# A change to a kernel

A Trainium2 kernel in Tile for eight cores. Each change is traced through the code before it is run; then its result is given, and at the end why.

## The inputs

From the reference program:

~~~python
D_MODEL = 1024
BATCH = 1
SEQ = 512
DEPTH = 2
N_MIXERS = 2
ATTN_PAIRS = ((128, 1), (512, 4), (2048, 16))
N_ATTN_GROUPS = len(ATTN_PAIRS)
HEADS_PER_GROUP = 8
HEAD_DIM = D_MODEL // HEADS_PER_GROUP
ATTN_WIDTH = HEADS_PER_GROUP * HEAD_DIM
QKV_WIDTH = N_ATTN_GROUPS * 3 * ATTN_WIDTH
N_ALIBI_HEADS = N_ATTN_GROUPS * HEADS_PER_GROUP
Q_BLOCK = 128
POOL_WINDOWS = (2, 4, 8, 16)
POOL_GROUPS = len(POOL_WINDOWS)
POOL_GROUP_DIM = D_MODEL // POOL_GROUPS
D_FF = ((8 * D_MODEL + 3 * 256 - 1) // (3 * 256)) * 256
N_ATTN_LAYERS = (DEPTH + 1) // 2
N_POOL_LAYERS = DEPTH // 2
RMS_EPS = 1e-6
kernel_name = "dilated_attn_pool_hybrid_trunk"
_drawn_inputs = setup_float32
def setup_float32(seed: int = 0) -> dict:
    key = jax.random.key(0)
    ks = jax.random.split(key, 13)
    f32 = jnp.float32
    nA, nP = N_ATTN_LAYERS, N_POOL_LAYERS
    return {
        "x": jax.random.normal(ks[0], (BATCH, SEQ, D_MODEL), f32),
        "attn_norm": 1.0 + 0.02 * jax.random.normal(ks[1], (nA, D_MODEL), f32),
        "w_qkv": jax.random.normal(ks[2], (nA, D_MODEL, QKV_WIDTH), f32) * D_MODEL ** -0.5,
        "w_attn_out": jax.random.normal(ks[3], (nA, ATTN_WIDTH, D_MODEL), f32) * ATTN_WIDTH ** -0.5,
        "pool_norm": 1.0 + 0.02 * jax.random.normal(ks[4], (nP, D_MODEL), f32),
        "w_pool_in": jax.random.normal(ks[5], (nP, D_MODEL, D_MODEL), f32) * D_MODEL ** -0.5,
        "w_pool_group": jax.random.normal(ks[6], (nP, POOL_GROUPS, POOL_GROUP_DIM, POOL_GROUP_DIM), f32) * POOL_GROUP_DIM ** -0.5,
        "pool_scale": 0.5 + 0.1 * jax.random.normal(ks[7], (nP, D_MODEL), f32),
        "ffn_norm": 1.0 + 0.02 * jax.random.normal(ks[8], (DEPTH, D_MODEL), f32),
        "w_ffn_gate_up": jax.random.normal(ks[9], (DEPTH, D_MODEL, 2 * D_FF), f32) * D_MODEL ** -0.5,
        "w_ffn_down": jax.random.normal(ks[10], (DEPTH, D_FF, D_MODEL), f32) * D_FF ** -0.5,
        "final_norm": 1.0 + 0.02 * jax.random.normal(ks[11], (D_MODEL,), f32),
    }
def setup_float32(seed=0):
    import zlib
    import numpy as np
    out = dict(_drawn_inputs(seed))
    spreads = {}
    factors = {'attn_norm': 4.712, 'pool_norm': 7.691, 'ffn_norm': 2.917, 'final_norm': 2.83}
    for name, (base, spread) in spreads.items():
        noise = np.random.default_rng([zlib.crc32(name.encode()), seed]).standard_normal(out[name].shape)
        drawn = base * np.exp(spread * noise) if base else spread * noise
        out[name] = __import__('jax').numpy.asarray(drawn.astype(out[name].dtype))
    for name, factor in factors.items():
        out[name] = (out[name] * factor).astype(out[name].dtype)
    return out
def setup_inputs():
    return {k: jnp.asarray(v).astype(jnp.bfloat16) for k, v in setup_float32(0).items()}
~~~

## The kernel

This version passes the check below.

~~~python
import numpy as np
import ml_dtypes
import concourse.bass as bass
import concourse.tile as tile
from concourse import mybir
BF = mybir.dt.bfloat16
F32 = mybir.dt.float32
F32R = mybir.dt.float32r
ALU = mybir.AluOpType
ACTF = mybir.ActivationFunctionType
AX = mybir.AxisListType
GROUP = [list(range(8))]
CORES = ("core_a", "core_b", "hbm")
EPS = 1e-6
ENG = mybir.EngineType
NEG = -1.0e30
def input_shard_spec():
    return {
        "w_attn_out": (None, None, CORES),
        "w_ffn_down": (None, None, CORES),
        "ffn_norm": (None, CORES),
        "pool_norm": (None, CORES),
        "pool_scale": (None, CORES),
    }
def _token_order():
    s = np.arange(128)
    return 4 * (s % 32) + s // 32
def _tables():
    bf = ml_dtypes.bfloat16
    tok = _token_order()
    c_bf = np.eye(128, dtype=np.float32).astype(bf)
    slopes = np.exp2(-8.0 * np.arange(1, 25, dtype=np.float32) / 24).reshape(3, 8)
    sl = np.zeros((8, 128, 3), np.float32)
    for h in range(8):
        sl[h, :, :] = slopes[:, h][None, :]
    q = tok
    dist = np.full((128, 2, 4, 128), NEG, np.float32)
    for v in range(2):
        d = 128 + q[:, None] - q[None, :]
        dist[:, v, 1] = np.where(d <= 128, -d, NEG)
        d = q[:, None] - q[None, :]
        dist[:, v, 2] = np.where(d >= 0, -d, NEG)
        for slot, n in ((0, 2 + v), (3, v)):
            i = 32 * n + q // 4
            j = np.arange(64)
            dd = i[:, None] - j[None, :]
            dist[:, v, slot, 0:64] = np.where(dd >= 0, -4.0 * dd, NEG)
            same = (i[:, None] - j[None, :]) % 4 == 0
            dist[:, v, slot, 64:128] = np.where((dd >= 0) & same, -4.0 * dd, NEG)
    dist = dist.reshape(128, 1024).astype(bf)
    band = np.zeros((8, 128, 3, 128), np.float32)
    for core in range(8):
        w = (2, 4, 8, 16)[core // 2]
        for kind in range(3):
            off = 128 if kind == 2 else 0
            lag = off + q[None, :] - q[:, None]
            cnt = np.minimum(q + 1, w) if kind == 0 else np.full(128, w)
            mat = ((lag >= 0) & (lag < w)) / cnt[None, :].astype(np.float32)
            mat = mat - (lag == 0)
            band[core, :, kind, :] = mat
    band = band.astype(bf)
    sel = np.zeros((128, 260), np.float32)
    p = np.arange(128)
    for n in range(2):
        sel[:, 128 * n : 128 * n + 128] = (p[:, None] % 32 == p[None, :] % 32) & ((p[None, :] % 64) // 32 == n)
    sel[:, 256:260] = p[:, None] // 32 == np.arange(4)[None, :]
    return c_bf, sl, dist, band, sel
def kernel(tc, ins, outs):
    from contextlib import ExitStack
    nc = tc.nc
    pid = nc.partition_id()
    c_bf_np, sl_np, dist_np, band_np, sel_np = _tables()
    t_bf = nc.inline_tensor(c_bf_np, name="t_bf")
    t_sl = nc.inline_tensor(sl_np, name="t_sl")
    t_dist = nc.inline_tensor(dist_np, name="t_dist")
    t_sel = nc.inline_tensor(sel_np, name="t_sel")
    t_band = nc.inline_tensor(band_np, name="t_band")
    x_d = ins["x"][0]
    out_d = outs[0][0]
    wq_d = ins["w_qkv"][0].rearrange("(k p) (b c) -> p k b c", p=128, b=9)
    wo_d = ins["w_attn_out"][0].rearrange("(k p) c -> p k c", p=128)
    wpi_d = ins["w_pool_in"][0].rearrange("(k p) c -> p k c", p=128)
    wpg_d = ins["w_pool_group"][0].rearrange("g (k p) c -> p g k c", p=128)
    wgu_d = [ins["w_ffn_gate_up"][l].rearrange("(k p) (u c) -> p k u c", p=128, u=2) for l in range(2)]
    wd_d = [ins["w_ffn_down"][l].rearrange("(r i) c -> i r c", r=8) for l in range(2)]
    J_ROWS = (128, 128, 96)
    with ExitStack() as ctx:
        sb = ctx.enter_context(tc.sbuf_pool(name="sb", bufs=1))
        wk = ctx.enter_context(tc.sbuf_pool(name="wk", bufs=2))
        ps = ctx.enter_context(tc.psum_pool(name="ps", bufs=1))
        def bank(shape, dtype=F32, name="mm"):
            return ps.tile(shape, dtype, name=name, tag="mm", bufs=8)
        ident_b = sb.tile([128, 128], BF, name="ident_b")
        ident_f = sb.tile([128, 128], F32, name="ident_f")
        ones_r = sb.tile([128, 128], F32R, name="ones_r")
        ones_b = sb.tile([128, 256], BF, name="ones_b")
        sel = sb.tile([128, 260], F32, name="sel")
        slp = sb.tile([128, 3], F32, name="slp")
        dist = sb.tile([128, 2, 4, 128], BF, name="dist", tag="XD")
        bias = sb.tile([128, 2, 4, 128], F32, name="bias")
        band = sb.tile([128, 3, 128], BF, name="band")
        g_rows = sb.tile([8, 128], BF, name="g_rows")
        g_attn_f = sb.tile([128, 8], F32, name="g_attn_f")
        gv_b = sb.tile([128, 4], BF, name="gv_b")
        gv = sb.tile([128, 5], F32, name="gv")
        gfin = sb.tile([128, 128], BF, name="gfin")
        expo = sb.tile([128, 8], F32, name="expo")
        x_nat = [sb.tile([128, 1024], BF, name=f"x_nat{n}", tag=f"X{n}" if n else "weffx") for n in range(4)]
        x_own = sb.tile([128, 4, 128], BF, name="x_own")
        wf = {
            b: sb.tile([128, 8, 128], F32R, name=f"wf{b}", tag=f"W{2 * (b // 3) + b % 3}") for b in (0, 1, 3, 4, 6, 7)
        }
        wv = [sb.tile([128, 8, 128], BF, name=f"wv{g}") for g in range(3)]
        wo = sb.tile([128, 8, 128], BF, name="wo")
        wgu = [[[sb.tile([128, 4, 352], BF, name=f"wgu{l}{u}{a}", tag=f"W{2 * u + a}" if l else f"G{2 * u + a}") for a in range(2)] for u in range(2)] for l in range(2)]
        wd = [[sb.tile([128, 8, 128], BF, name=f"wd{l}{j}", tag=(f"W{4 + j}" if j < 2 else "D3") if l else f"D{j}") for j in range(3)] for l in range(2)]
        wpi = [sb.tile([128, 4, 256], BF, name=f"wpi{a}", tag="XD" if a else "X1") for a in range(2)]
        wpg = sb.tile([128, 2, 128], BF, name="wpg")
        xT = [sb.tile([128, 8, 256], BF, name=f"xT{h}") for h in range(2)]
        xTf = [sb.tile([128, 8, 256], F32R, name=f"xTf{h}") for h in range(2)]
        o_own = [sb.tile([128, 256], BF, name=f"o_own{h}") for h in range(2)]
        o_all = [sb.tile([128, 8, 256], BF, name=f"o_all{h}") for h in range(2)]
        res = [sb.tile([128, 512], F32, name=f"res{s}") for s in range(3)]
        resg = [sb.tile([128, 512], F32, name=f"resg{s}", tag="resg") for s in range(2)]
        xg = [[sb.tile([128, 256], BF, name=f"xg{s}{h}", tag=f"xg{s % 2}{h}") for h in range(2)] for s in range(3)]
        xa = [[sb.tile([128, 8, 256], BF, name=f"xa{s}{h}") for h in range(2)] for s in range(2)]
        xa.append(xa[0])
        ssc = [[sb.tile([128, 2], F32, name=f"ssc{s}{h}") for h in range(2)] for s in range(3)]
        ssa = [[sb.tile([128, 8, 2], F32, name=f"ssa{s}{h}") for h in range(2)] for s in range(3)]
        hT = [[[sb.tile([128, 256], BF, name=f"hT{l}{h}{j}", tag=f"hT{h}{j}") for j in range(3)] for h in range(2)] for l in range(2)]
        hA = [[[sb.tile([128, 8, 256], BF, name=f"hA{h}{j}") for j in range(3)] for h in range(2)]]
        hA.append(hA[0])
        fin = [sb.tile([128, 72], F32, name=f"fin{n}") for n in range(4)]
        fina = [sb.tile([128, 8, 72], F32, name=f"fina{n}") for n in range(4)]
        shared = [t[:] for t in o_all]
        for h in range(2):
            shared += [xa[s][h][:] for s in range(2)] + [ssa[s][h][:] for s in range(3)]
            shared += [hA[0][h][j][:] for j in range(3)]
        shared += [t[:] for t in fina]
        n_sems = 2 + 6 + 6 + 12 + 4
        cc = ctx.enter_context(tc.collective(replica_groups=GROUP, shared_outs=shared, sems=n_sems))
        ctx.enter_context(tc.manual_schedule(engines={ENG.PE, ENG.Activation, ENG.DVE, ENG.Pool, ENG.SP}))
        sem_it = iter(cc.sems)
        def gather(dst, src):
            sem = next(sem_it)
            inc = cc.remote_dma_broadcast_einops(dst, src, remote_sem=sem, repeat="R p f -> S p R f")
            cc.wait_inc(sem, inc, acquire=[dst])
        sent = {}
        st = {}
        def load_x(n):
            nc.sync.dma_start(
                out=x_nat[n][:], in_=x_d[128 * n : 128 * n + 128, :].rearrange("(i c) d -> c i d", c=4)
            )
        def load_wq(b):
            src = wq_d[:, :, b, bass.ds(pid * 128, 128)]
            if b % 3 == 2:
                nc.sync.dma_start(out=wv[b // 3][:], in_=src)
            else:
                st[b] = wk.tile([128, 8, 128], BF, name="wst", tag="y", bufs=4)
                nc.sync.dma_start(out=st[b][:], in_=src)
        def conv(b, eng=None, lo=0, hi=8):
            (eng or nc.gpsimd).tensor_copy(wf[b][:, lo:hi, :], st[b][:, lo:hi, :])
        def load_after(load, inst):
            tc.add_manual_dep(
                load.ins, inst.ins.name,
                mybir.DependencyInfo(mybir.DependencyClass.Sync, mybir.DependencyReason.DATA),
                reason="keeps the exchange ahead of the load",
            )
        def load_gu(l, u, a):
            return nc.sync.dma_start(
                out=wgu[l][u][a][:], in_=wgu_d[l][:, 4 * a : 4 * a + 4, u, bass.ds(pid * 352, 352)]
            )
        def load_down(l, j):
            rows = J_ROWS[j]
            return nc.sync.dma_start(out=wd[l][j][0:rows], in_=wd_d[l][128 * j : 128 * j + rows])
        load_x(0)
        load_x(1)
        nc.scalar.dma_start(out=ident_b[:], in_=t_bf[:, :])
        nc.scalar.dma_start(out=g_rows[:], in_=ins["attn_norm"][0].rearrange("(k p) -> k p", p=128))
        load_wq(0)
        load_wq(1)
        load_x(2)
        load_x(3)
        load_wq(3)
        load_wq(4)
        nc.vector.memset(ones_b[:], 1.0)
        nc.vector.tensor_copy(ones_r[:], ones_b[:, 0:128])
        nc.gpsimd.memset(expo[:], -0.5)
        nc.scalar.preload_act_table(ACTF.Exp)
        def warm(n):
            w = bank([128, 256])
            for _ in range(n):
                nc.tensor.matmul(w[:], lhsT=ones_b[:, 0:128], rhs=ones_b[:], start=True, stop=True)
        def rstd_cols(dst, sumsq, cols):
            t = wk.tile([128, 8], F32, name="rs_t")
            nc.vector.tensor_scalar(t[:, 0:cols], sumsq, 1.0 / 1024, EPS, ALU.mult, ALU.add)
            nc.gpsimd.tensor_tensor(dst, t[:, 0:cols], expo[:, 0:cols], ALU.pow)
        def rows_diag(rcol):
            dg = wk.tile([128, 2, 128], F32R, name="dg")
            for n in range(2):
                nc.vector.tensor_scalar(dg[:, n], ident_f[:], rcol[:, n : n + 1], None, ALU.mult)
            return dg
        def rows_mm(dst, dg):
            pr = bank([128, 256])
            nc.tensor.matmul(pr[:], lhsT=ones_r[:], rhs=dg[:].rearrange("p n t -> p (n t)"), start=True, stop=True)
            nc.scalar.copy(dst, pr[:])
        ss0 = sb.tile([128, 4], F32, name="ss0")
        r0 = sb.tile([128, 4], F32, name="r0")
        rb0 = [sb.tile([128, 256], F32, name=f"rb0{h}") for h in range(2)]
        rv12 = [sb.tile([128, 4], F32, name=f"rv12{h}") for h in range(2)]
        def x_square(n):
            junk = xT[n // 2][:, 4 * (n % 2) : 4 * (n % 2) + 4, :].rearrange("p k t -> p (k t)")
            nc.scalar.activation(junk, x_nat[n][:], ACTF.Square, accum_out=ss0[:, n : n + 1])
        def x_transpose(n, k_act):
            h, lo = n // 2, 128 * (n % 2)
            pt = bank([128, 8, 128], BF)
            for k in range(8):
                nc.tensor.transpose(pt[:, k, :], x_nat[n][:, 128 * k : 128 * k + 128], ident_b[:])
            nc.vector.tensor_tensor(
                xTf[h][:, 0:k_act, lo : lo + 128], pt[:, 0:k_act, :],
                g_attn_f[:, 0:k_act].unsqueeze(2).to_broadcast([128, k_act, 128]), ALU.mult,
            )
            for k in range(k_act, 8):
                nc.scalar.activation(xTf[h][:, k, lo : lo + 128], pt[:, k, :], ACTF.Copy, scale=g_attn_f[:, k : k + 1])
        def x_rstd(h):
            rstd_cols(r0[:, 2 * h : 2 * h + 2], ss0[:, 2 * h : 2 * h + 2], 2)
        def x_cast(h):
            nc.scalar.copy(xT[h][:], xTf[h][:].bitcast(F32))
        def v_masks(h):
            mk = wk.tile([128, 2, 4], F32, name="mk")
            for n in range(2):
                nc.vector.tensor_scalar(mk[:, n], sel[:, 256:260], r0[:, 2 * h + n : 2 * h + n + 1], None, ALU.mult)
            return mk
        def v_scales(h, mk):
            pv = bank([128, 4])
            for n in range(2):
                nc.tensor.matmul(pv[:], lhsT=sel[:, 128 * n : 128 * n + 128], rhs=mk[:, n], start=(n == 0), stop=(n == 1))
            nc.vector.tensor_copy(rv12[h][:], pv[:])
        qT = [[sb.tile([128, 256], F32R if g == 0 else F32, name=f"qT{g}{h}") for h in range(2)] for g in range(3)]
        kT = [[sb.tile([128, 256], F32R if g == 0 else F32, name=f"kT{g}{h}") for h in range(2)] for g in range(3)]
        v0 = [sb.tile([128, 2, 128], BF, name=f"v0{h}") for h in range(2)]
        v12 = [sb.tile([128, 4, 128], BF, name=f"v12{h}") for h in range(2)]
        def qk_mm(g, j, h):
            acc = bank([128, 256])
            w = wf[3 * g + j]
            for k in range(8):
                nc.tensor.matmul(acc[:], lhsT=w[:, k, :], rhs=xTf[h][:, k, :], start=(k == 0), stop=(k == 7))
            return acc
        def qk_evac(g, j, h, acc):
            if j == 0:
                nc.vector.scalar_tensor_tensor(qT[g][h][:], acc[:], 128.0 ** -0.5, rb0[h][:], ALU.mult, ALU.mult)
            else:
                nc.vector.tensor_tensor(kT[g][h][:], acc[:], rb0[h][:], ALU.mult)
        def qk(g, h):
            for j in range(2):
                qk_evac(g, j, h, qk_mm(g, j, h))
        def v_first(h):
            acc = bank([128, 2, 128])
            for n in range(2):
                for k in range(8):
                    nc.tensor.matmul(
                        acc[:, n, :], lhsT=xT[h][:, k, 128 * n : 128 * n + 128], rhs=wv[0][:, k, :],
                        start=(k == 0), stop=(k == 7),
                    )
            for n in range(2):
                nc.scalar.activation(v0[h][:, n, :], acc[:, n, :], ACTF.Copy, scale=r0[:, 2 * h + n : 2 * h + n + 1])
        def v_rest(h):
            acc = bank([128, 4, 128])
            for c in range(4):
                for k in range(8):
                    for g in (1, 2):
                        for n in range(2):
                            at = 64 * (g - 1) + 32 * n
                            nc.tensor.matmul(
                                acc[at : at + 32, c, :], lhsT=xT[h][:, k, 128 * n + 32 * c : 128 * n + 32 * c + 32],
                                rhs=wv[g][:, k, :], start=(k == 0), stop=(k == 7), tile_position=(0, at),
                            )
            nc.vector.tensor_tensor(
                v12[h][:], acc[:], rv12[h][:].unsqueeze(2).to_broadcast([128, 4, 128]), ALU.mult
            )
        def s_mm(n):
            h, lo = n // 2, 128 * (n % 2)
            first = {0: 2, 1: 1, 2: 0, 3: 0}[n]
            s = bank([128, 4, 128])
            q0 = qT[0][h][:, lo : lo + 128]
            if first <= 1:
                m = n - 1
                nc.tensor.matmul(
                    s[:, 1, :], lhsT=q0, rhs=kT[0][m // 2][:, 128 * (m % 2) : 128 * (m % 2) + 128], start=True, stop=True
                )
            nc.tensor.matmul(s[:, 2, :], lhsT=q0, rhs=kT[0][h][:, lo : lo + 128], start=True, stop=True)
            for slot, kh in ((3, h), (0, 0)):
                if slot == 0 and first > 0:
                    continue
                for g in (1, 2):
                    for c in range(4):
                        keys = kT[g][kh][:].rearrange("p (n c i) -> p n c i", n=2, c=4)[:, :, c, :]
                        nc.tensor.matmul(
                            s[32 * c : 32 * c + 32, slot, 64 * (g - 1) : 64 * g],
                            lhsT=qT[g][h][:, lo + 32 * c : lo + 32 * c + 32], rhs=keys, start=True, stop=True,
                            tile_position=(0, 32 * c),
                        )
            return s, slice(first, 4)
        def s_exp(n, s, sl):
            sneg = wk.tile([128, 4, 128], F32, name="sneg", tag="y", bufs=4)
            nmax = wk.tile([128, 1], F32, name="nmax")
            den = wk.tile([128, 1], F32, name="den")
            prob = wk.tile([128, 4, 128], BF, name="prob")
            nc.vector.tensor_tensor(sneg[:, sl, :], s[:, sl, :], bias[:, n % 2, sl, :], ALU.add)
            nc.vector.tensor_reduce(nmax[:], sneg[:, sl, :], AX.XY, ALU.max, negate=True)
            nc.scalar.activation(prob[:, sl, :], sneg[:, sl, :], ACTF.Exp, bias=nmax[:], accum_out=den[:])
            return prob, den, sl
        def s_norm(prob, den, sl):
            nc.vector.reciprocal(den[:], den[:])
            nc.vector.tensor_scalar(prob[:, sl, :], prob[:, sl, :], den[:], None, ALU.mult)
        def p_transpose(prob, den, sl):
            pt = bank([128, 4, 128], BF)
            pT = wk.tile([128, 4, 128], BF, name="pT")
            for t in range(sl.start, 4):
                nc.tensor.transpose(pt[:, t, :], prob[:, t, :], ident_b[:])
            nc.scalar.copy(pT[:, sl, :], pt[:, sl, :])
            return pT
        def pv_mm(n, o, pT, first):
            h, lo = n // 2, 128 * (n % 2)
            ops = [(o[:, lo : lo + 128], v0[h][:, n % 2, :], pT[:, 2, :])]
            if first <= 1:
                ops.append((o[:, lo : lo + 128], v0[(n - 1) // 2][:, (n - 1) % 2, :], pT[:, 1, :]))
            for slot, kh in ((3, h), (0, 0)):
                if slot == 0 and first > 0:
                    continue
                for c in range(4):
                    at = lo + 32 * c
                    ops.append((o[:, at : at + 32], v12[kh][:, c, :], pT[:, slot, 32 * c : 32 * c + 32]))
            for i, (dst, l, r) in enumerate(ops):
                nc.tensor.matmul(dst, lhsT=l, rhs=r, start=(i == 0), stop=(i == len(ops) - 1), skip_group_check=True)
        rcol = [[sb.tile([128, 2], F32, name=f"rcol{s}{h}") for h in range(2)] for s in range(3)]
        rrow = {
            (s, h): sb.tile([128, 256], F32, name=f"rrow{s}{h}", tag=f"rrow{h}") for s in (0, 2) for h in range(2)
        }
        def publish(s, h, acc):
            hs = slice(256 * h, 256 * h + 256)
            x_new = res[s][:, hs]
            if s == 0:
                xg_inst = nc.vector.tensor_scalar(xg[s][h][:], acc[:], gv[:, 0:1], None, ALU.mult)
            else:
                scale = gv[:, 1:2] if s == 1 else gv[:, 4:5]
                xg_inst = nc.vector.scalar_tensor_tensor(xg[s][h][:], acc[:], scale, resg[s - 1][:, hs], ALU.mult, ALU.add)
            sent[s, h] = xg_inst
            gather(xa[s][h][:], xg[s][h][:])
            if s == 0:
                nc.vector.tensor_copy(x_new, acc[:])
            elif s == 1:
                nc.vector.tensor_tensor(x_new, acc[:], res[0][:, hs], ALU.add)
            else:
                nc.vector.scalar_tensor_tensor(x_new, acc[:], gv[:, 3:4], res[1][:, hs], ALU.mult, ALU.add)
            sq = wk.tile([128, 256], BF, name="sq")
            nc.scalar.activation(sq[:], x_new, ACTF.Square)
            if s < 2:
                nc.scalar.activation(resg[s][:, hs], x_new, ACTF.Copy, scale=gv[:, s + 1 : s + 2])
            return sq
        def send_ss(s, h, sq):
            pc = bank([128, 2])
            for n in range(2):
                nc.tensor.matmul(pc[:, n : n + 1], lhsT=sq[:, 128 * n : 128 * n + 128], rhs=ones_b[:, 0:1], start=True, stop=True)
            nc.vector.tensor_copy(ssc[s][h][:], pc[:])
            gather(ssa[s][h][:], ssc[s][h][:])
        def stats(s, h):
            tot = wk.tile([128, 2], F32, name="tot")
            nc.vector.tensor_reduce(tot[:], ssa[s][h][:].rearrange("p r n -> p n r"), AX.X, ALU.add)
            rstd_cols(rcol[s][h][:], tot[:], 2)
        def w_out(h):
            acc = bank([128, 256])
            for n in range(2):
                nc.tensor.matmul(
                    acc[:, 128 * n : 128 * n + 128], lhsT=x_own[:, 2 * h + n, :], rhs=ident_b[:],
                    start=(n == 0), stop=False, skip_group_check=True,
                )
            for k in range(8):
                nc.tensor.matmul(acc[:], lhsT=wo[:, k, :], rhs=o_all[h][:, k, :], start=False, stop=(k == 7), skip_group_check=True)
            return acc
        def gu_mm(l, h, u, j):
            rows = J_ROWS[j]
            cs = slice(128 * j, 128 * j + rows)
            p = bank([128, 256])
            for k in range(8):
                nc.tensor.matmul(p[0:rows], lhsT=wgu[l][u][k // 4][:, k % 4, cs], rhs=xa[2 * l][h][:, k, :], start=(k == 0), stop=(k == 7))
            return p
        def gu_evac(l, h, j, pg, pu):
            rows = J_ROWS[j]
            r = rrow[2 * l, h]
            gn = wk.tile([128, 256], F32, name="gn")
            sg = wk.tile([128, 256], F32, name="sg")
            nc.vector.tensor_tensor(gn[0:rows], pg[0:rows], r[0:rows], ALU.mult)
            nc.scalar.activation(sg[0:rows], gn[0:rows], ACTF.Silu)
            nc.vector.tensor_tensor(sg[0:rows], sg[0:rows], r[0:rows], ALU.mult)
            sent[l, h, j] = nc.vector.tensor_tensor(hT[l][h][j][0:rows], pu[0:rows], sg[0:rows], ALU.mult)
            gather(hA[l][h][j][0:rows], hT[l][h][j][0:rows])
        def gate_up(l, h, mid, tail):
            pend = None
            for j in range(3):
                pg = gu_mm(l, h, 0, j)
                for f in mid.get(j, ()):
                    f()
                if pend:
                    gu_evac(l, h, *pend)
                pu = gu_mm(l, h, 1, j)
                pend = (j, pg, pu)
                if j > 0 or 1 not in mid:
                    gu_evac(l, h, *pend)
                    pend = None
                for f in tail.get(j, ()):
                    f()
        def down(l, h, between=()):
            acc = bank([128, 256])
            i = 0
            for j in range(3):
                rows = J_ROWS[j]
                for k in range(8):
                    nc.tensor.matmul(acc[:], lhsT=wd[l][j][0:rows, k, :], rhs=hA[l][h][j][0:rows, k, :], start=(i == 0), stop=(i == 23))
                    i += 1
                if j == 0:
                    for f in between:
                        f()
            return acc
        weff = sb.tile([128, 8, 128], BF, name="weff", tag="weffx")
        wpT = [sb.tile([128, 1024], BF, name=f"wpT{c}", tag=f"X{2 + c}") for c in range(2)]
        def fold_transpose(c):
            pt = bank([128, 8, 128], BF)
            for k in range(8):
                nc.tensor.transpose(pt[:, k, :], wpi[k // 4][:, k % 4, 128 * c : 128 * c + 128], ident_b[:])
            nc.scalar.copy(wpT[c][:].rearrange("p (k m) -> p k m", k=8), pt[:])
        def fold_mm(a):
            acc = bank([128, 4, 128])
            for k in range(4):
                for c in range(2):
                    kk = 4 * a + k
                    nc.tensor.matmul(acc[:, k, :], lhsT=wpT[c][:, 128 * kk : 128 * kk + 128], rhs=wpg[:, c, :], start=(c == 0), stop=(c == 1))
            nc.vector.tensor_copy(weff[:, 4 * a : 4 * a + 4, :], acc[:])
        vp = [sb.tile([128, 128], BF, name=f"vp{n}") for n in range(4)]
        def pool_in(h):
            accs = []
            for n in range(2):
                acc = bank([128, 128])
                for k in range(8):
                    nc.tensor.matmul(acc[:], lhsT=xa[1][h][:, k, 128 * n : 128 * n + 128], rhs=weff[:, k, :], start=(k == 0), stop=(k == 7))
                accs.append(acc)
            return accs
        def pool_band(h, accs):
            nc.vector.tensor_scalar(vp[2 * h][:], accs[0][:], rcol[1][h][:, 0:1], None, ALU.mult)
            nc.scalar.activation(vp[2 * h + 1][:], accs[1][:], ACTF.Copy, scale=rcol[1][h][:, 1:2])
            acc = bank([128, 256])
            for n in (2 * h, 2 * h + 1):
                lo = 128 * (n % 2)
                nc.tensor.matmul(acc[:, lo : lo + 128], lhsT=vp[n][:], rhs=band[:, 0 if n == 0 else 1, :], start=True, stop=(n == 0))
                if n > 0:
                    nc.tensor.matmul(acc[:, lo : lo + 128], lhsT=vp[n - 1][:], rhs=band[:, 2, :], start=False, stop=True)
            return acc
        def down_last(n):
            h, lo = n // 2, 128 * (n % 2)
            acc = bank([128, 128])
            nc.tensor.matmul(acc[:], lhsT=res[2][:, 128 * n : 128 * n + 128], rhs=ident_f[:], start=True, stop=False)
            i = 0
            for j in range(3):
                rows = J_ROWS[j]
                for k in range(8):
                    nc.tensor.matmul(acc[:], lhsT=hA[1][h][j][0:rows, k, lo : lo + 128], rhs=wd[1][j][0:rows, k, :], start=False, stop=(i == 23))
                    i += 1
            junk = wk.tile([128, 128], BF, name="junk2")
            nc.scalar.activation(junk[:], acc[:], ACTF.Square, accum_out=fin[n][:, 64:65])
            nc.vector.tensor_tensor(fin[n][:, 0:64].bitcast(BF), acc[:], gfin[:], ALU.mult)
            gather(fina[n][:, :, 0:65], fin[n][:, 0:65])
        def finish(n):
            tot = wk.tile([128, 1], F32, name="ftot")
            rf = wk.tile([128, 1], F32, name="frs")
            nc.vector.tensor_reduce(tot[:], fina[n][:, :, 64], AX.X, ALU.add)
            rstd_cols(rf[:], tot[:], 1)
            y = wk.tile([128, 8, 128], BF, name="y", tag="y", bufs=4)
            nc.vector.tensor_scalar(y[:], fina[n][:, :, 0:64].bitcast(BF), rf[:], None, ALU.mult)
            rows = out_d[128 * n : 128 * n + 128, :].rearrange("(i c) d -> c i d", c=4)
            nc.sync.dma_start(out=rows, in_=y[:].rearrange("p r f -> p (r f)"))
        grp = pid // 2
        load_wq(6)
        load_wq(7)
        nc.sync.dma_start(out=sel[:], in_=t_sel[:, :])
        nc.sync.dma_start(out=slp[:], in_=t_sl[bass.ds(pid, 1), :, :].squeeze(0))
        nc.sync.dma_start(out=dist[:].rearrange("p a b c -> p (a b c)"), in_=t_dist[:, :])
        load_wq(2)
        load_wq(5)
        load_wq(8)
        nc.sync.dma_start(out=wo[:], in_=wo_d)
        for n in range(4):
            nc.sync.dma_start(
                out=x_own[:, n, :],
                in_=x_d[128 * n : 128 * n + 128, bass.ds(pid * 128, 128)].rearrange("(i c) d -> c i d", c=4),
            )
        for i, nm in enumerate((("ffn_norm", 0), ("pool_norm", 0), ("ffn_norm", 1), ("pool_scale", 0))):
            nc.sync.dma_start(out=gv_b[:, i : i + 1], in_=ins[nm[0]][nm[1]].rearrange("(p o) -> p o", o=1))
        for a in range(2):
            for u in range(2):
                load_gu(0, u, a)
        load_down(0, 0)
        warm(16)
        pg8 = bank([128, 8], BF)
        nc.tensor.transpose(pg8[:], g_rows[:], ident_b[0:8, 0:8])
        nc.vector.tensor_copy(g_attn_f[:], pg8[:])
        nc.vector.tensor_copy(ident_f[:], ident_b[:])
        x_square(0)
        x_square(1)
        x_transpose(0, 5)
        x_rstd(0)
        conv(0, nc.vector, 0, 4)
        conv(0, None, 4, 8)
        x_transpose(1, 5)
        dg = rows_diag(r0[:, 0:2])
        warm(6)
        a0 = qk_mm(0, 0, 0)
        conv(1)
        x_transpose(2, 5)
        a1 = qk_mm(0, 1, 0)
        x_transpose(3, 5)
        rows_mm(rb0[0][:], dg)
        qk_evac(0, 0, 0, a0)
        qk_evac(0, 1, 0, a1)
        x_square(2)
        x_square(3)
        conv(3)
        b0 = qk_mm(0, 0, 1)
        conv(4)
        b1 = qk_mm(0, 1, 1)
        x_rstd(1)
        dg = rows_diag(r0[:, 2:4])
        qk(1, 0)
        x_cast(0)
        conv(6)
        conv(7)
        b2 = qk_mm(1, 0, 1)
        rows_mm(rb0[1][:], dg)
        b3 = qk_mm(1, 1, 1)
        qk_evac(0, 0, 1, b0)
        qk_evac(0, 1, 1, b1)
        qk_evac(1, 0, 1, b2)
        mk = [v_masks(h) for h in range(2)]
        nc.vector.tensor_scalar(bias[:, :, 1:3, :], dist[:, :, 1:3, :], slp[:, 0:1], None, ALU.mult)
        for v in range(2):
            nc.gpsimd.tensor_scalar(bias[:, v, 0:4:3, 0:64], dist[:, v, 0:4:3, 0:64], slp[:, 1:2], None, ALU.mult)
            nc.gpsimd.tensor_scalar(bias[:, v, 0:4:3, 64:128], dist[:, v, 0:4:3, 64:128], slp[:, 2:3], None, ALU.mult)
        qk_evac(1, 1, 1, b3)
        qk(2, 0)
        x_cast(1)
        v_scales(0, mk[0])
        v_scales(1, mk[1])
        s0 = s_mm(0)
        s1 = s_mm(1)
        p0 = s_exp(0, *s0)
        p1 = s_exp(1, *s1)
        v_first(0)
        s_norm(*p0)
        s_norm(*p1)
        v_rest(0)
        t0 = p_transpose(*p0)
        t1 = p_transpose(*p1)
        o = bank([128, 256])
        pv_mm(0, o, t0, 2)
        pv_mm(1, o, t1, 1)
        done_a = nc.vector.tensor_copy(o_own[0][:], o[:])
        gather(o_all[0][:], o_own[0][:])
        for j in (1, 2):
            load_after(load_down(0, j), done_a)
        qk(2, 1)
        s2 = s_mm(2)
        s3 = s_mm(3)
        nc.vector.tensor_copy(gv[:, 0:4], gv_b[:])
        nc.vector.tensor_tensor(gv[:, 4:5], gv[:, 2:3], gv[:, 3:4], ALU.mult)
        p2 = s_exp(2, *s2)
        wo_a = w_out(0)
        sq0 = publish(0, 0, wo_a)
        p3 = s_exp(3, *s3)
        for a in range(2):
            load_after(
                nc.sync.dma_start(out=wpi[a][:], in_=wpi_d[:, 4 * a : 4 * a + 4, bass.ds(grp * 256, 256)]),
                sent[0, 0],
            )
        nc.sync.dma_start(
            out=wpg[:], in_=wpg_d[:, bass.ds(grp, 1), :, bass.ds((pid % 2) * 128, 128)].squeeze(1)
        )
        v_first(1)
        send_ss(0, 0, sq0)
        s_norm(*p2)
        s_norm(*p3)
        v_rest(1)
        t2 = p_transpose(*p2)
        t3 = p_transpose(*p3)
        nc.scalar.preload_act_table(ACTF.Silu)
        o = bank([128, 256])
        pv_mm(2, o, t2, 0)
        pv_mm(3, o, t3, 0)
        done_b = nc.vector.tensor_copy(o_own[1][:], o[:])
        gather(o_all[1][:], o_own[1][:])
        for a in range(2):
            load_after(load_gu(1, a, 0), done_b)
        hold = {}
        def rows_prep(s, h):
            stats(s, h)
            hold[s, h] = rows_diag(rcol[s][h])
        def rows_put(s, h):
            return lambda: rows_mm(rrow[s, h][:], hold[s, h])
        def late_w_out():
            hold["sq"] = publish(0, 1, w_out(1))
            for a in range(2):
                load_after(load_gu(1, a, 1), sent[0, 1])
        rows_prep(0, 0)
        gate_up(
            0, 0, {1: [rows_put(0, 0), late_w_out], 2: [lambda: fold_transpose(0), lambda: fold_transpose(1)]},
            {1: [lambda: send_ss(0, 1, hold["sq"])]},
        )
        for j in range(2):
            load_after(load_down(1, j), sent[0, 0, 2])
        nc.sync.dma_start(out=band[:], in_=t_band[bass.ds(pid, 1), :, :, :].squeeze(0))
        rows_prep(0, 1)
        fold_mm(0)
        fold_mm(1)
        gate_up(0, 1, {1: [rows_put(0, 1)]}, {})
        load_after(load_down(1, 2), sent[0, 1, 0])
        nc.sync.dma_start(
            out=gfin[:], in_=ins["final_norm"][bass.ds(pid * 128, 128)].partition_broadcast(128)
        )
        sqa = publish(1, 0, down(0, 0))
        acc = down(0, 1, [lambda: send_ss(1, 0, sqa)])
        stats(1, 0)
        sqb = publish(1, 1, acc)
        pin = pool_in(0)
        send_ss(1, 1, sqb)
        sqa = publish(2, 0, pool_band(0, pin))
        stats(1, 1)
        pin = pool_in(1)
        send_ss(2, 0, sqa)
        sqb = publish(2, 1, pool_band(1, pin))
        rows_prep(2, 0)
        gate_up(
            1, 0, {0: [lambda: send_ss(2, 1, sqb)], 1: [rows_put(2, 0)], 2: [lambda: rows_prep(2, 1)]}, {}
        )
        gate_up(1, 1, {1: [rows_put(2, 1)]}, {})
        down_last(0)
        down_last(1)
        finish(0)
        down_last(2)
        finish(1)
        down_last(3)
        finish(2)
        finish(3)
~~~

## The check

Each version is built for the chip and then run in the instruction-level simulator with its race detector on. The run must end, and the outputs must be finite and agree with the reference within bounds. A version can fail by a data race, a semaphore race, a deadlock, NaN or inf, wrong values, a read of memory that it has not written, or a refusal by the build. The simulator fills memory that was never written with NaN and refuses most reads of bytes that still belong to an earlier tile. Tile gives a tile its slot at its first write; tiles of one tag take their slots in the order in which the code first writes them, while other ready work may be reordered; a deadlock over slots is found when the kernel is built.

## Change 1, to the kernel above

~~~diff
--- before.py
+++ after.py
@@ -3,6 +3,7 @@
 import concourse.bass as bass
 import concourse.tile as tile
 from concourse import mybir
+from concourse.masks import make_identity
 BF = mybir.dt.bfloat16
 F32 = mybir.dt.float32
 F32R = mybir.dt.float32r
@@ -28,7 +29,6 @@
 def _tables():
     bf = ml_dtypes.bfloat16
     tok = _token_order()
-    c_bf = np.eye(128, dtype=np.float32).astype(bf)
     slopes = np.exp2(-8.0 * np.arange(1, 25, dtype=np.float32) / 24).reshape(3, 8)
     sl = np.zeros((8, 128, 3), np.float32)
     for h in range(8):
@@ -64,13 +64,12 @@
     for n in range(2):
         sel[:, 128 * n : 128 * n + 128] = (p[:, None] % 32 == p[None, :] % 32) & ((p[None, :] % 64) // 32 == n)
     sel[:, 256:260] = p[:, None] // 32 == np.arange(4)[None, :]
-    return c_bf, sl, dist, band, sel
+    return sl, dist, band, sel
 def kernel(tc, ins, outs):
     from contextlib import ExitStack
     nc = tc.nc
     pid = nc.partition_id()
-    c_bf_np, sl_np, dist_np, band_np, sel_np = _tables()
-    t_bf = nc.inline_tensor(c_bf_np, name="t_bf")
+    sl_np, dist_np, band_np, sel_np = _tables()
     t_sl = nc.inline_tensor(sl_np, name="t_sl")
     t_dist = nc.inline_tensor(dist_np, name="t_dist")
     t_sel = nc.inline_tensor(sel_np, name="t_sel")
@@ -91,10 +90,11 @@
         def bank(shape, dtype=F32, name="mm"):
             return ps.tile(shape, dtype, name=name, tag="mm", bufs=8)
         ident_b = sb.tile([128, 128], BF, name="ident_b")
-        ident_f = sb.tile([128, 128], F32, name="ident_f")
+        ident_r = sb.tile([128, 128], F32R, name="ident_r")
+        ident_f = ident_r[:].bitcast(F32)
         ones_r = sb.tile([128, 128], F32R, name="ones_r")
         ones_b = sb.tile([128, 256], BF, name="ones_b")
-        sel = sb.tile([128, 260], F32, name="sel")
+        sel = sb.tile([128, 260], F32, name="sel", tag="rrow1")
         slp = sb.tile([128, 3], F32, name="slp")
         dist = sb.tile([128, 2, 4, 128], BF, name="dist", tag="XD")
         bias = sb.tile([128, 2, 4, 128], F32, name="bias")
@@ -120,23 +120,23 @@
         xTf = [sb.tile([128, 8, 256], F32R, name=f"xTf{h}") for h in range(2)]
         o_own = [sb.tile([128, 256], BF, name=f"o_own{h}") for h in range(2)]
         o_all = [sb.tile([128, 8, 256], BF, name=f"o_all{h}") for h in range(2)]
-        res = [sb.tile([128, 512], F32, name=f"res{s}") for s in range(3)]
+        res = [sb.tile([128, 512], F32R if s == 2 else F32, name=f"res{s}") for s in range(3)]
         resg = [sb.tile([128, 512], F32, name=f"resg{s}", tag="resg") for s in range(2)]
         xg = [[sb.tile([128, 256], BF, name=f"xg{s}{h}", tag=f"xg{s % 2}{h}") for h in range(2)] for s in range(3)]
         xa = [[sb.tile([128, 8, 256], BF, name=f"xa{s}{h}") for h in range(2)] for s in range(2)]
         xa.append(xa[0])
         ssc = [[sb.tile([128, 2], F32, name=f"ssc{s}{h}") for h in range(2)] for s in range(3)]
-        ssa = [[sb.tile([128, 8, 2], F32, name=f"ssa{s}{h}") for h in range(2)] for s in range(3)]
+        ssa = [[sb.tile([128, 9, 2], F32, name=f"ssa{s}{h}") for h in range(2)] for s in range(3)]
         hT = [[[sb.tile([128, 256], BF, name=f"hT{l}{h}{j}", tag=f"hT{h}{j}") for j in range(3)] for h in range(2)] for l in range(2)]
         hA = [[[sb.tile([128, 8, 256], BF, name=f"hA{h}{j}") for j in range(3)] for h in range(2)]]
         hA.append(hA[0])
-        fin = [sb.tile([128, 72], F32, name=f"fin{n}") for n in range(4)]
-        fina = [sb.tile([128, 8, 72], F32, name=f"fina{n}") for n in range(4)]
+        fin = [sb.tile([128, 65], F32, name=f"fin{n}") for n in range(4)]
+        fina = [sb.tile([128, 9, 65], F32, name=f"fina{n}") for n in range(4)]
         shared = [t[:] for t in o_all]
         for h in range(2):
-            shared += [xa[s][h][:] for s in range(2)] + [ssa[s][h][:] for s in range(3)]
+            shared += [xa[s][h][:] for s in range(2)] + [ssa[s][h][:, 0:8] for s in range(3)]
             shared += [hA[0][h][j][:] for j in range(3)]
-        shared += [t[:] for t in fina]
+        shared += [t[:, 0:8] for t in fina]
         n_sems = 2 + 6 + 6 + 12 + 4
         cc = ctx.enter_context(tc.collective(replica_groups=GROUP, shared_outs=shared, sems=n_sems))
         ctx.enter_context(tc.manual_schedule(engines={ENG.PE, ENG.Activation, ENG.DVE, ENG.Pool, ENG.SP}))
@@ -147,8 +147,8 @@
             cc.wait_inc(sem, inc, acquire=[dst])
         sent = {}
         st = {}
-        def load_x(n):
-            nc.sync.dma_start(
+        def load_x(n, eng):
+            eng.dma_start(
                 out=x_nat[n][:], in_=x_d[128 * n : 128 * n + 128, :].rearrange("(i c) d -> c i d", c=4)
             )
         def load_wq(b):
@@ -173,32 +173,35 @@
         def load_down(l, j):
             rows = J_ROWS[j]
             return nc.sync.dma_start(out=wd[l][j][0:rows], in_=wd_d[l][128 * j : 128 * j + rows])
-        load_x(0)
-        load_x(1)
-        nc.scalar.dma_start(out=ident_b[:], in_=t_bf[:, :])
+        load_x(0, nc.scalar)
+        load_x(1, nc.scalar)
+        make_identity(nc, ident_b[:])
         nc.scalar.dma_start(out=g_rows[:], in_=ins["attn_norm"][0].rearrange("(k p) -> k p", p=128))
         load_wq(0)
         load_wq(1)
-        load_x(2)
-        load_x(3)
+        load_x(2, nc.sync)
+        load_x(3, nc.sync)
         load_wq(3)
         load_wq(4)
         nc.vector.memset(ones_b[:], 1.0)
         nc.vector.tensor_copy(ones_r[:], ones_b[:, 0:128])
         nc.gpsimd.memset(expo[:], -0.5)
+        for h in range(2):
+            for s in range(3):
+                nc.gpsimd.memset(ssa[s][h][:, 8, :], EPS)
+        for n in range(4):
+            nc.gpsimd.memset(fina[n][:, 8, 64:65], EPS)
         nc.scalar.preload_act_table(ACTF.Exp)
         def warm(n):
             w = bank([128, 256])
             for _ in range(n):
                 nc.tensor.matmul(w[:], lhsT=ones_b[:, 0:128], rhs=ones_b[:], start=True, stop=True)
         def rstd_cols(dst, sumsq, cols):
-            t = wk.tile([128, 8], F32, name="rs_t")
-            nc.vector.tensor_scalar(t[:, 0:cols], sumsq, 1.0 / 1024, EPS, ALU.mult, ALU.add)
-            nc.gpsimd.tensor_tensor(dst, t[:, 0:cols], expo[:, 0:cols], ALU.pow)
+            nc.gpsimd.tensor_tensor(dst, sumsq, expo[:, 0:cols], ALU.pow)
         def rows_diag(rcol):
             dg = wk.tile([128, 2, 128], F32R, name="dg")
             for n in range(2):
-                nc.vector.tensor_scalar(dg[:, n], ident_f[:], rcol[:, n : n + 1], None, ALU.mult)
+                nc.vector.tensor_scalar(dg[:, n], ident_f, rcol[:, n : n + 1], None, ALU.mult)
             return dg
         def rows_mm(dst, dg):
             pr = bank([128, 256])
@@ -213,16 +216,20 @@
             nc.scalar.activation(junk, x_nat[n][:], ACTF.Square, accum_out=ss0[:, n : n + 1])
         def x_transpose(n, k_act):
             h, lo = n // 2, 128 * (n % 2)
-            pt = bank([128, 8, 128], BF)
+            pt = [bank([128, k_act, 128], BF), bank([128, 8 - k_act, 128], BF)]
             for k in range(8):
-                nc.tensor.transpose(pt[:, k, :], x_nat[n][:, 128 * k : 128 * k + 128], ident_b[:])
+                dst = pt[0][:, k, :] if k < k_act else pt[1][:, k - k_act, :]
+                nc.tensor.transpose(dst, x_nat[n][:, 128 * k : 128 * k + 128], ident_b[:])
             nc.vector.tensor_tensor(
-                xTf[h][:, 0:k_act, lo : lo + 128], pt[:, 0:k_act, :],
+                xTf[h][:, 0:k_act, lo : lo + 128], pt[0][:],
                 g_attn_f[:, 0:k_act].unsqueeze(2).to_broadcast([128, k_act, 128]), ALU.mult,
             )
             for k in range(k_act, 8):
-                nc.scalar.activation(xTf[h][:, k, lo : lo + 128], pt[:, k, :], ACTF.Copy, scale=g_attn_f[:, k : k + 1])
+                nc.scalar.activation(
+                    xTf[h][:, k, lo : lo + 128], pt[1][:, k - k_act, :], ACTF.Copy, scale=g_attn_f[:, k : k + 1]
+                )
         def x_rstd(h):
+            nc.vector.tensor_scalar(ss0[:, 2 * h : 2 * h + 2], ss0[:, 2 * h : 2 * h + 2], 1.0 / 1024, EPS, ALU.mult, ALU.add)
             rstd_cols(r0[:, 2 * h : 2 * h + 2], ss0[:, 2 * h : 2 * h + 2], 2)
         def x_cast(h):
             nc.scalar.copy(xT[h][:], xTf[h][:].bitcast(F32))
@@ -354,16 +361,16 @@
             else:
                 nc.vector.scalar_tensor_tensor(x_new, acc[:], gv[:, 3:4], res[1][:, hs], ALU.mult, ALU.add)
             sq = wk.tile([128, 256], BF, name="sq")
-            nc.scalar.activation(sq[:], x_new, ACTF.Square)
+            nc.scalar.activation(sq[:], x_new.bitcast(F32) if s == 2 else x_new, ACTF.Square)
             if s < 2:
-                nc.scalar.activation(resg[s][:, hs], x_new, ACTF.Copy, scale=gv[:, s + 1 : s + 2])
+                nc.gpsimd.tensor_scalar(resg[s][:, hs], x_new, gv[:, s + 1 : s + 2], None, ALU.mult)
             return sq
         def send_ss(s, h, sq):
             pc = bank([128, 2])
             for n in range(2):
                 nc.tensor.matmul(pc[:, n : n + 1], lhsT=sq[:, 128 * n : 128 * n + 128], rhs=ones_b[:, 0:1], start=True, stop=True)
-            nc.vector.tensor_copy(ssc[s][h][:], pc[:])
-            gather(ssa[s][h][:], ssc[s][h][:])
+            nc.vector.tensor_scalar(ssc[s][h][:], pc[:], 1.0 / 1024, None, ALU.mult)
+            gather(ssa[s][h][:, 0:8], ssc[s][h][:])
         def stats(s, h):
             tot = wk.tile([128, 2], F32, name="tot")
             nc.vector.tensor_reduce(tot[:], ssa[s][h][:].rearrange("p r n -> p n r"), AX.X, ALU.add)
@@ -418,7 +425,7 @@
                 for k in range(8):
                     nc.tensor.matmul(acc[:], lhsT=wd[l][j][0:rows, k, :], rhs=hA[l][h][j][0:rows, k, :], start=(i == 0), stop=(i == 23))
                     i += 1
-                if j == 0:
+                if j == 1:
                     for f in between:
                         f()
             return acc
@@ -445,9 +452,10 @@
                     nc.tensor.matmul(acc[:], lhsT=xa[1][h][:, k, 128 * n : 128 * n + 128], rhs=weff[:, k, :], start=(k == 0), stop=(k == 7))
                 accs.append(acc)
             return accs
-        def pool_band(h, accs):
+        def pool_scaled(h, accs):
             nc.vector.tensor_scalar(vp[2 * h][:], accs[0][:], rcol[1][h][:, 0:1], None, ALU.mult)
             nc.scalar.activation(vp[2 * h + 1][:], accs[1][:], ACTF.Copy, scale=rcol[1][h][:, 1:2])
+        def pool_band(h):
             acc = bank([128, 256])
             for n in (2 * h, 2 * h + 1):
                 lo = 128 * (n % 2)
@@ -458,7 +466,7 @@
         def down_last(n):
             h, lo = n // 2, 128 * (n % 2)
             acc = bank([128, 128])
-            nc.tensor.matmul(acc[:], lhsT=res[2][:, 128 * n : 128 * n + 128], rhs=ident_f[:], start=True, stop=False)
+            nc.tensor.matmul(acc[:], lhsT=res[2][:, 128 * n : 128 * n + 128], rhs=ident_r[:], start=True, stop=False)
             i = 0
             for j in range(3):
                 rows = J_ROWS[j]
@@ -466,16 +474,16 @@
                     nc.tensor.matmul(acc[:], lhsT=hA[1][h][j][0:rows, k, lo : lo + 128], rhs=wd[1][j][0:rows, k, :], start=False, stop=(i == 23))
                     i += 1
             junk = wk.tile([128, 128], BF, name="junk2")
-            nc.scalar.activation(junk[:], acc[:], ACTF.Square, accum_out=fin[n][:, 64:65])
+            nc.scalar.activation(junk[:], acc[:], ACTF.Square, scale=1.0 / 32, accum_out=fin[n][:, 64:65])
             nc.vector.tensor_tensor(fin[n][:, 0:64].bitcast(BF), acc[:], gfin[:], ALU.mult)
-            gather(fina[n][:, :, 0:65], fin[n][:, 0:65])
+            gather(fina[n][:, 0:8, 0:65], fin[n][:, 0:65])
         def finish(n):
             tot = wk.tile([128, 1], F32, name="ftot")
             rf = wk.tile([128, 1], F32, name="frs")
             nc.vector.tensor_reduce(tot[:], fina[n][:, :, 64], AX.X, ALU.add)
             rstd_cols(rf[:], tot[:], 1)
             y = wk.tile([128, 8, 128], BF, name="y", tag="y", bufs=4)
-            nc.vector.tensor_scalar(y[:], fina[n][:, :, 0:64].bitcast(BF), rf[:], None, ALU.mult)
+            nc.vector.tensor_scalar(y[:], fina[n][:, 0:8, 0:64].bitcast(BF), rf[:], None, ALU.mult)
             rows = out_d[128 * n : 128 * n + 128, :].rearrange("(i c) d -> c i d", c=4)
             nc.sync.dma_start(out=rows, in_=y[:].rearrange("p r f -> p (r f)"))
         grp = pid // 2
@@ -499,20 +507,20 @@
             for u in range(2):
                 load_gu(0, u, a)
         load_down(0, 0)
-        warm(16)
+        warm(11)
         pg8 = bank([128, 8], BF)
         nc.tensor.transpose(pg8[:], g_rows[:], ident_b[0:8, 0:8])
         nc.vector.tensor_copy(g_attn_f[:], pg8[:])
-        nc.vector.tensor_copy(ident_f[:], ident_b[:])
+        nc.vector.tensor_copy(ident_r[:], ident_b[:])
         x_square(0)
         x_square(1)
         x_transpose(0, 5)
+        conv(0, None, 4, 8)
         x_rstd(0)
+        x_transpose(1, 5)
         conv(0, nc.vector, 0, 4)
-        conv(0, None, 4, 8)
-        x_transpose(1, 5)
         dg = rows_diag(r0[:, 0:2])
-        warm(6)
+        warm(8)
         a0 = qk_mm(0, 0, 0)
         conv(1)
         x_transpose(2, 5)
@@ -584,10 +592,10 @@
             out=wpg[:], in_=wpg_d[:, bass.ds(grp, 1), :, bass.ds((pid % 2) * 128, 128)].squeeze(1)
         )
         v_first(1)
-        send_ss(0, 0, sq0)
         s_norm(*p2)
         s_norm(*p3)
         v_rest(1)
+        send_ss(0, 0, sq0)
         t2 = p_transpose(*p2)
         t3 = p_transpose(*p3)
         nc.scalar.preload_act_table(ACTF.Silu)
@@ -610,8 +618,10 @@
                 load_after(load_gu(1, a, 1), sent[0, 1])
         rows_prep(0, 0)
         gate_up(
-            0, 0, {1: [rows_put(0, 0), late_w_out], 2: [lambda: fold_transpose(0), lambda: fold_transpose(1)]},
-            {1: [lambda: send_ss(0, 1, hold["sq"])]},
+            0, 0, {
+                1: [rows_put(0, 0), late_w_out, lambda: fold_transpose(0), lambda: fold_transpose(1)],
+                2: [lambda: send_ss(0, 1, hold["sq"])],
+            }, {},
         )
         for j in range(2):
             load_after(load_down(1, j), sent[0, 0, 2])
@@ -629,15 +639,17 @@
         stats(1, 0)
         sqb = publish(1, 1, acc)
         pin = pool_in(0)
+        pool_scaled(0, pin)
         send_ss(1, 1, sqb)
-        sqa = publish(2, 0, pool_band(0, pin))
+        sqa = publish(2, 0, pool_band(0))
         stats(1, 1)
         pin = pool_in(1)
+        pool_scaled(1, pin)
         send_ss(2, 0, sqa)
-        sqb = publish(2, 1, pool_band(1, pin))
+        sqb = publish(2, 1, pool_band(1))
         rows_prep(2, 0)
         gate_up(
-            1, 0, {0: [lambda: send_ss(2, 1, sqb)], 1: [rows_put(2, 0)], 2: [lambda: rows_prep(2, 1)]}, {}
+            1, 0, {1: [rows_put(2, 0), lambda: send_ss(2, 1, sqb)], 2: [lambda: rows_prep(2, 1)]}, {}
         )
         gate_up(1, 1, {1: [rows_put(2, 1)]}, {})
         down_last(0)
~~~

### Trace

1. The hunks in order.
- `make_identity(nc, ident_b[:])` replaces the table `t_bf` and its DMA.
- `ident_f` becomes an F32 bitcast of `ident_r` (F32R).
- `sel` moves to tag `rrow1`.
- `res[2]` becomes F32R.
- `ssa` grows to 9 rows. `fin` shrinks to 65 columns, and `fina` becomes 9 x 65. The shared parts are rows 0:8.
- `load_x` takes an engine.
- Pool memsets put EPS in row 8, and `rstd_cols` is only the pow.
- `x_transpose` uses two banks.
- `resg` is written by `nc.gpsimd.tensor_scalar` instead of ScalarE.
- `send_ss` scales by 1/1024.
- `between` runs at j == 1.
- `pool_scaled` is split from `pool_band`.
- The last matmul uses `ident_r`, and the final Square has scale 1/32.
- Warm counts, the conv order, the place of `send_ss(0, 0, sq0)` and the `gate_up` callbacks change.

2. Is `ident_b` written before its first read? `make_identity` stands ahead of the `pg8` transpose, and it writes the same tile. Its body is not printed, but the name and argument give a 128 x 128 identity. Then `tensor_copy(ident_r[:], ident_b[:])` writes the tile that `rows_diag` reads through the bitcast. Closed.

3. Does `sel` on `rrow1` collide? The slot's tiles are `sel` (1040 bytes), `rrow01` and `rrow21` (1024 bytes each). The last reader of `sel` is `v_scales(1, mk[1])`. `rrow01` is first written by `rows_put(0, 1)` inside `gate_up(0, 1, ...)`, much later in PE and ACT order. `rrow21` follows the last `gu_evac(0, 1, ...)`. Closed.

4. Do the statistics keep their value? `ssc` holds the sum over 1024, and the reduce over `p r n -> p n r` takes nine rows, eight shares plus EPS. The final path has (1/32)^2 = 1/1024, and row 8 column 64 is EPS. Only column 64 of row 8 is read, and the output read is `fina[n][:, 0:8, 0:64]`. In `x_rstd` the scale and EPS are applied in place before the pow. The remote writes touch rows 0 to 7 and the memset touches row 8, so no byte is shared. Values agree.

5. Is the F32R path legal? `res[2]` is written by a VectorE instruction with an F32R output, and `ident_r` by a copy. Both matmul operands are F32R, and the Square reads it bitcast to F32. The group starts with `start=True` over the whole [128, 128]. The rounding is of the kind that `xTf` already has. Closed.

6. Do the extra banks of `x_transpose` stall? If the banks went round strictly in PE order they would be warm 0, `pg8` 1, t0 2 and 3, t1 4 and 5, warm 6, a0 7, t2 0 and 1, a1 2, t3 3 and 4, `pr` 5, b0 6, b1 7, and b1 would need a0 evacuated. `qk_evac(0, 0, 0, a0)` stands before it and needs only `rb0[0]`, from `pr` in bank 5. No cycle. In `gate_up(0, 0)` the pending pg and pu, the second pg, `pr`, `w_out` and two folds make seven, and the next pu makes eight; each is evacuated without needing a later PE write. Closed.

7. Is the new Pool instruction legal? `nc.gpsimd.tensor_scalar(resg[s][:, hs], x_new, gv[...], None, ALU.mult)` has `res`, `gv` and `resg`, all in SBUF. The Trainium skill's PSUM page bars GpSimd from PSUM only, and no PSUM operand appears. Legal.

8. What slot does that write need? `resg = [... tag="resg") for s in range(2)]` in pool `sb` with bufs=1 gives one slot for both tiles. `resg[0]` is read by `xg_inst` of `publish(1, 0)` (columns 0:256) and of `publish(1, 1)` (columns 256:512). `resg[1]` is first written in `publish(1, 0)`. That write must therefore wait for the VectorE `xg_inst` of `publish(1, 1)`, which stands later in the code.

9. How did that wait resolve before the change? ScalarE held it. Between the two publishes PE runs `down(0, 1)` and the `send_ss(1, 0)` matmuls. Their `sqa` comes from the Square ahead of the held write. VectorE runs the `ssc` write, the `stats(1, 0)` reduce and then the `xg_inst`. ScalarE had nothing in this stretch that they need, provided the exchange is not issued by ScalarE. Since that version passes, the exchange cannot be on ScalarE's queue, or the `ssa10` exchange would stand behind the held write.

10. What does Pool now hold back? Behind the held write in Pool order stands the pow of `stats(1, 0)`, which writes `rcol[1][0]`. Its readers come with `pool_scaled(0, pin)`, after `publish(1, 1)`. The pow alone makes no cycle.

11. Does Pool also issue `gather(ssa[1][0][:, 0:8], ...)`? The body of `remote_dma_broadcast_einops` is left out. The printed lines narrow it. The Trainium skill's DMA page names SP, ACT and Pool as issuers of DMAs. ScalarE is excluded by step 9. If SP issued the exchanges, a later `nc.sync` load would already stand behind them in the same queue, whereas `load_after` adds a Sync edge because it "keeps the exchange ahead of the load". For example, `load_after(load_down(0, j), done_a)` directly follows `gather(o_all[0][:], o_own[0][:])`. Such edges have a purpose only if another queue issues the exchange, and Pool is what remains.

12. Following that through with Pool under `manual_schedule`, in code order: Pool reaches the `resg[1]` write of `publish(1, 0)` and waits for VectorE's `xg_inst` of `publish(1, 1)`. The exchange of `ssc[1][0]` stands behind it on Pool. VectorE stands at `tensor_reduce(tot[:], ssa[1][0]...)` of `stats(1, 0)`, which needs that exchange. The `xg_inst` of `publish(1, 1)` stands behind that reduce on VectorE. The ring closes: Pool write, VectorE `xg_inst`, VectorE reduce, Pool exchange, Pool write. All eight cores run the same code, so none breaks it.

13. Remaining places. `send_ss(0, 0)` after `v_rest(1)` still precedes `rows_prep(0, 0)`. `send_ss(2, 1)` in mid[1] precedes `rows_prep(2, 1)` in mid[2]. Splitting `pool_scaled` keeps `vp` written before `pool_band` reads it, with `vp[1]` there for n = 2. `send_ss(0, 1)` in mid[2] follows `late_w_out`, which sets `hold["sq"]`. These close.

14. Weighing. Values, identities, row 8 and banks hold. The one open fault is the `resg` slot, whose new writer is Pool. It rests on the exchange being issued from Pool, which steps 9 and 11 support indirectly. If so, the cycle does not depend on timing and the build would find it. The forecast is a deadlock over the `resg` slot.

Verdict before the run: it deadlocks (chance of passing: 35 in 100).

### Result

The version deadlocked.

~~~text
concourse.bass_interp.DeadlockException: Deadlock detected!
Tile resg1_169 (needed by I-1333, InstTensorScalarPtr from kernel.py::366) is waiting for a slot of tag 'resg' of pool 'sb' (bufs=1); all of that tag's slots are held by resg0_168.
If the tiles on a line above must be live at the same time, raise bufs= for their tag or give some of them another tag.
Core 0, ins I-1355, InstRemoteDMABroadcastHostgenTriggerAnt from kernel.py::146 deadlocked waiting for instruction I-1333, InstTensorScalarPtr from kernel.py::366 to start in instruction I-1355
Core 0, ins I-1356, InstRemoteWaitInc from kernel.py::147 deadlocked waiting for instruction I-1355, InstRemoteDMABroadcastHostgenTriggerAnt from kernel.py::146 to complete in instruction I-1356
Core 0, ins I-1366, InstTensorReduce from kernel.py::376 deadlocked waiting for instruction I-1356, InstRemoteWaitInc from kernel.py::147 to complete in instruction I-1366
Core 0, ins I-1367, InstTensorTensor from kernel.py::200 deadlocked waiting for instruction I-1366, InstTensorReduce from kernel.py::376 to complete in instruction I-1367
Core 0, ins I-1367, InstTensorTensor from kernel.py::200 deadlocked waiting for instruction I-1356, InstRemoteWaitInc from kernel.py::147 to start in instruction I-1367
Core 0, ins I-1368, InstTensorScalarPtr from kernel.py::354 deadlocked waiting for instruction I-1366, InstTensorReduce from kernel.py::376 to start in instruction I-1368
Core 0, ins I-1369, InstRemoteDMABroadcastHostgenTriggerAnt from kernel.py::146 deadlocked waiting for instruction I-1368, InstTensorScalarPtr from kernel.py::354 to complete in instruction I-1369
Core 0, ins I-1369, InstRemoteDMABroadcastHostgenTriggerAnt from kernel.py::146 deadlocked waiting for instruction I-1367, InstTensorTensor from kernel.py::200 to start in instruction I-1369
Core 0, ins I-1369, InstRemoteDMABroadcastHostgenTriggerAnt from kernel.py::146 deadlocked waiting for instruction I-1356, InstRemoteWaitInc from kernels/tile_own_
~~~

## Trying a fix

Steps 8 and 12 found this: I-1333, the Pool write needing `resg1_169`, waits for the slot `resg0_168` holds, and trigger I-1355, reduce I-1366 and `xg_inst` I-1368 close the ring; the message is cut. `resg[1]` needs a slot already dead, and `XD` costs no space.

~~~diff
--- before.py
+++ after.py
@@ -122,5 +122,5 @@
         o_all = [sb.tile([128, 8, 256], BF, name=f"o_all{h}") for h in range(2)]
         res = [sb.tile([128, 512], F32R if s == 2 else F32, name=f"res{s}") for s in range(3)]
-        resg = [sb.tile([128, 512], F32, name=f"resg{s}", tag="resg") for s in range(2)]
+        resg = [sb.tile([128, 512], F32, name=f"resg{s}", tag="XD" if s else "resg") for s in range(2)]
         xg = [[sb.tile([128, 256], BF, name=f"xg{s}{h}", tag=f"xg{s % 2}{h}") for h in range(2)] for s in range(3)]
         xa = [[sb.tile([128, 8, 256], BF, name=f"xa{s}{h}") for h in range(2)] for s in range(2)]
~~~

Tag `XD` holds `dist`, then `wpi[1]`, each 2048 bytes like `resg[1]`. The last reads of `wpi[1]` are the fold transposes of `gate_up(0, 0)`, ahead of `publish(1, 0)` in PE order, so the Pool write waits for nothing later. No byte is added, where a slot of its own might not fit. The remaining risk is a second fault in the bank order, the F32R matmul or row 8 that the deadlock hid; the trace closed those, so passing is likely. Chance of passing: 85 in 100.

The patched version passed the check.

The run confirms that the ring is gone and that no second fault stood behind it; the patched version was not run on a chip. The patch cures the fault and keeps every hunk of the change: the write stays on Pool, and `resg[1]` waits only for the last use of `wpi[1]`, which stands earlier. "needs a slot already dead" is too strong, since a slot of its own would also break the ring, if space allows. The other hunks passed together and were not tested alone.

## Why change 1 failed

The deciding rule is that the one slot of a tag with bufs=1 is freed only after the last use of its tile, and under `manual_schedule` the first write of the next tile, which waits for the slot, holds everything queued behind it on its engine. It comes from the message and the code.

Before the change the slot was the same, but the waiting write was on ScalarE, where nothing queued behind it was needed before the `xg_inst` of `publish(1, 1)`.

On a chip. The build stops while the instructions are being ordered, so no program exists and nothing reaches a chip.

The trace in hindsight. Steps 8, 11 and 12 decided it: the slot, the queue that issues the exchange, and the ring.

Step 11 rested on a left-out body, inferring Pool as issuer from the purpose of `load_after`. The message bears it out by having the exchange trigger wait for the Pool write to start. Step 10 holds too: the pow is held, but it is not what closes the ring. The 1040 and 1024 bytes of step 3 recount correctly. The doubts closed in steps 2 to 6 and 13 concern lines that the patched version keeps. The Pool instruction of step 7 stays there unchanged, and only the slot of `resg[1]` is another.

To carry over. When the first write to a tile in a one-slot tag moves to another engine, list every use of the slot's previous tile, and check whether anything queued behind the write on the new engine, an exchange trigger included, is needed before the last of them.
